# A change to a kernel

A Trainium2 kernel in raw Bass. Each change is traced through the code before it is run; then its result is given, and at the end why.

## The inputs

From the reference program:

~~~python
D_MODEL = 1024
BATCH = 1
SEQ = 256
DEPTH = 2
CHUNK = 64
N_MIXERS = 2
HEAD_SIZE = 64
N_HEADS = D_MODEL // HEAD_SIZE
D_FF = 4 * D_MODEL
CONV_WIDTH = 3
D_DECAY_LORA = 64
D_AAA_LORA = 64
D_MV_LORA = 32
D_GATE_LORA = 160
N_CONV_LAYERS = (DEPTH + 1) // 2
N_RWKV_LAYERS = DEPTH // 2
N_VRES = max(N_RWKV_LAYERS - 1, 0)
N_MOD = 6
NORM_EPS = 1e-6
GN_EPS = 64e-5
Q_BLOCK = 128
HEAD_DIM = 64
A_HEADS = D_MODEL // HEAD_DIM
A_KV_HEADS = 4
IDX_HEADS = 8
IDX_DIM = 64
TOPK_MAX = 256
B_HEADS = D_MODEL // HEAD_DIM
D_FF_2 = 4 * D_MODEL
ROPE_THETA = 10000.0
EPS = 1e-6
N_A = DEPTH // 2
N_B = DEPTH - N_A
A_Q = A_HEADS * HEAD_DIM
A_KV = A_KV_HEADS * HEAD_DIM
A_QI = IDX_HEADS * IDX_DIM
A_IN = A_Q + 2 * A_KV + A_QI + IDX_DIM + IDX_HEADS
A_SPLITS = [A_Q, A_Q + A_KV, A_Q + 2 * A_KV, A_Q + 2 * A_KV + A_QI, A_Q + 2 * A_KV + A_QI + IDX_DIM]
B_QK = B_HEADS * HEAD_DIM
B_KV_IN = 2 * B_QK + B_HEADS
_drawn_inputs = setup_inputs
def setup_inputs(seed=0):
    out = dict(first_inputs(seed))
    for name, value in second_inputs(seed + 1).items():
        if name != "x":
            out[name + "_2"] = value
    return out
def setup_inputs(seed=0):
    import zlib
    import numpy as np
    out = dict(_drawn_inputs(seed))
    spreads = {}
    factors = {'rw_w1': 6.603,
     'rw_w2': 5.769,
     'rw_a0': 2.797,
     'rw_a1': 3.127,
     'rw_a2': 2.884,
     'rw_ln_w': 2.964,
     'rw_ln_b': 4.306,
     'g_kv_2': 29.45,
     'g_attn_b_2': 28.976,
     'g_mlp_2': 4.816,
     'g_final_2': 30.468}
    for name, (base, spread) in spreads.items():
        noise = np.random.default_rng([zlib.crc32(name.encode()), seed]).standard_normal(out[name].shape)
        drawn = base * np.exp(spread * noise) if base else spread * noise
        out[name] = __import__('jax').numpy.asarray(drawn.astype(out[name].dtype))
    for name, factor in factors.items():
        out[name] = (out[name] * factor).astype(out[name].dtype)
    return out
~~~

## The kernel

This version passes the check below. Parts that the changes do not touch are left out, as marked.

~~~python
import itertools
from contextlib import ExitStack
import concourse.bass as bass
import numpy as np
from concourse import mybir
ALU = mybir.AluOpType
ACT = mybir.ActivationFunctionType
F32 = mybir.dt.float32
F32R = mybir.dt.float32r
AX_X = mybir.AxisListType.X
P = 128
SEQ = 256
# ... lines 13 to 19 left out
PAIRS = HEADS // 2
SLOTS = PAIRS // 2
CHUNK = 64
CHUNKS = SEQ // CHUNK
# ... lines 24 to 52 left out
def constant_table():
# ... lines 54 to 81 left out
    tok = np.arange(QT)[None, :, None] * P + i[:, None, None]
# ... lines 83 to 86 left out
def build(nc, A, out):
    with ExitStack() as ctx:
# ... lines 89 to 137 left out
        def c_(name):
            lo, hi = CONST_COLS[name]
            i = max(i for i in range(3) if CONST_AT[i] <= lo)
            return const[i][:, lo - CONST_AT[i]:hi - CONST_AT[i]]
        ident, mean_w, ones_w, head_ones, head_mean, rot_w = (c_(n) for n in ("ident", "mean", "ones", "head_ones", "head_mean", "rot"))
        level_t = c_("level_t").rearrange("p (j q) -> p j q", j=6)
# ... lines 144 to 189 left out
        PACKED = [P, 2, CHUNKS, CHUNK]
        DOUBLE = [P, 2, CHUNKS, 2 * CHUNK]
# ... lines 192 to 202 left out
        v_tok, inv_t, bk_tok = [], [], []
# ... lines 204 to 207 left out
        nb_t, nk_t = ([pair_new(f"{n}{i}", DOUBLE) for i in range(2)] for n in ("nb_t", "nk_t"))
        ar = [scratch_new("ar0", DOUBLE)]
        b_fm, k_fm = (scratch_new(n, PACKED) for n in ("b_fm", "k_fm"))
# ... lines 211 to 213 left out
        n_m = [scratch_new(f"n_m{i}", PACKED) for i in range(2)]
# ... lines 215 to 217 left out
        t1 = at("t1", PACKED, rstd_off)
# ... lines 219 to 249 left out
        acc = [ctx.enter_context(nc.psum_tensor(f"acc{i}", [P, 2, SEQ], F32)) for i in range(4)]
        un_pair = ctx.enter_context(nc.psum_tensor("un", [P, 2, 2, SEQ], F32))
        side_pair = ctx.enter_context(nc.psum_tensor("side", [P, 2, 2, SEQ], F32))
        un = [un_pair[:, i, :, :] for i in range(2)]
# ... lines 254 to 268 left out
        def flat(b):
            return b[:, :, :].rearrange("p a s -> p (a s)")
        def bank4(b):
            return b[:, :, :].rearrange("p a s -> p (a s)").rearrange("p (c q) -> p c q", c=CHUNKS)
# ... lines 273 to 304 left out
        U_RWV = add_dense(A["rw_w_rkv"][0, 2], D)
# ... lines 306 to 330 left out
        BESIDE_SLOT = (U_RWV + 2, U_RWV + 3)
# ... lines 332 to 339 left out
        SLOT_SET = (2, 0, 1, 0)
        SLOT_AR = (0, 1, 2, 0)
# ... lines 342 to 372 left out
        hi_made, lo_made, unit_done, un_free = (sem(n) for n in ("hi_made", "lo_made", "unit_done", "un_free"))
# ... lines 374 to 438 left out
        for j in WKV_LEVELS:
            wkv_prepare += [("t1", j, 0), ("t1", j, 1), ("dx", j, 0), ("dx", j, 1)]
        WKV_CHAIN_AFTER = (0, 1, 1, 5, 6, 8, 11, 12, 14, 16, 18, 20)
        wkv_chain = [(step, c, 0) for c in range(CHUNKS) for step in ("rhs", "u", "sy")]
        WKV_STEPS = []
        for n, step in enumerate(wkv_prepare):
            WKV_STEPS.append(step)
# ... lines 446 to 450 left out
        def late(m, j):
            return joined(m, j)[:, :, 1, :]
        def wkv_steps(slot):
            for step, j, q in WKV_STEPS:
                chain_step = step in ("rhs", "u", "sy")
                if 0 <= slot - chain_step < SLOTS:
                    yield step, slot - chain_step, j, q
        HEAD = (slice(0, HD), slice(HD, P))
        def pair_banks(b, p):
            if b == 0 and p == 1:
                return acc[2], acc[3]
            return (acc[0], acc[1]) if p < (PAIRS_BESIDE if b else A_BESIDE) else (un[0], un[1])
        four_banks = (acc[3], acc[2], acc[3], un[0])
        def two_pairs(b, at_=0):
            return flat(b)[:, at_:at_ + P].rearrange("p (q s) -> p q s", q=2)
        def half_bank(b, at_):
            return flat(b)[:, 2 * P * at_:2 * P * (at_ + 1)].rearrange("p (c q) -> p c q", c=CHUNKS)
# ... lines 468 to 474 left out
        def _(sp):
            def load_unit(u):
                if u >= NSTAGE:
                    sp.wait_ge(lo_made, 2 * (u - NSTAGE + 1))
                if u == BESIDE_SLOT[0] + NSTAGE:
                    sp.wait_ge(sem("y_done"), CHUNKS)
                if u == BESIDE_SLOT[1] + NSTAGE:
# ... lines 482 to 551 left out
        g_done, v_done, gk_done, tok_done, tok_out, inv_ready, lak_ready, chain_input = (
            sem(n) for n in ("g_done", "v_done", "gk_done", "tok_done", "tok_out", "inv_ready", "lak_ready", "chain_input"))
        nm_ready, t1_done, t1_out, dx_done = (sem(n) for n in ("nm_ready", "t1_done", "t1_out", "dx_done"))
# ... lines 555 to 569 left out
        def _(pool):
# ... lines 571 to 573 left out
            def link(ins):
                count[0] += 1
                ins.then_inc(chain, 1)
                pool.wait_ge(chain, count[0])
# ... lines 578 to 589 left out
            def build_bk(s):
# ... lines 591 to 594 left out
                G.tensor_tensor(b_fm[:].rearrange("p q c s -> p (q c s)"), rw_a[:, t, :].rearrange("p q s -> p (q s)"),
# ... lines 596 to 598 left out
            def build_ar(s):
                if s == 2:
                    pool.wait_ge(lo_made, 2 * (BESIDE_SLOT[1] + 1))
# ... lines 602 to 604 left out
                m, nkk, wc = packed(ar[SLOT_AR[s]][:]), in_chunks(rw_kk[:, t, :]), in_chunks(w_cum[:])
                G.tensor_copy(m[:, :, 0:1], nkk[:, :, 0:1])
                G.tensor_tensor(m[:, :, 1:CHUNK], nkk[:, :, 1:CHUNK], wc[:, :, 0:CHUNK - 1], ALU.mult)
                link(G.tensor_tensor(m[:, :, CHUNK:2 * CHUNK], in_chunks(rw_r[:, t, :]), wc, ALU.mult))
# ... lines 609 to 625 left out
                G.tensor_tensor(rw_v[:, t, :], rw_v[:, t, :], g_wkv[:, t, :], ALU.mult).then_inc(bonus_gated, 1)
            def group_add(j):
                pool.wait_ge(scaled, j + 1)
                pool.wait_ge(bonus_gated, j + 1)
                t = slice(*GN_GROUPS[j])
                G.tensor_tensor(rw_k[:, t, :], rw_k[:, t, :], rw_v[:, t, :], ALU.add).then_inc(group_done, 1)
            pool.wait_ge(const_mid_in, 16)
            for s in range(SLOTS):
# ... lines 634 to 647 stand in the diff
                if s >= 2:
                    group_gate(s - 2)
                    group_add(s - 2)
                gate_products(s)
            group_weigh(2)
            group_gate(2)
            group_gate(3)
            group_add(2)
# ... lines 656 to 658 left out
            for r in range(N_ROPE):
# ... lines 660 to 665 left out
                if r in (ROPE_K, ROPE_Q, ROPE_Q + 1):
                    u = U_QA + 1 + r - ROPE_K
                    pool.wait_ge(rope_done, r + 1)
                    pool.wait_ge(lo_made, 2 * u)
                    for s in range(2):
# ... lines 671 to 673 left out
                        ins.then_inc(lo_made, 1)
# ... lines 675 to 683 left out
        def _(act):
            A_ = nc.scalar.activation
            def split_half(u, s):
# ... lines 687 to 694 left out
                if u == U_F:
                    A_(four_of(w_hi[u % 2], half), four_times(stage[u % NSTAGE], half), ACT.Copy).then_inc(hi_made, 1)
                    return
                A_(w_hi[u % 2][:, half, 0:n], stage[u % NSTAGE][:, half, 0:n], ACT.Copy).then_inc(hi_made, 1)
# ... lines 699 to 703 left out
            def link(ins):
                count[0] += 1
                ins.then_inc(chain, 1)
                act.wait_ge(chain, count[0])
# ... lines 708 to 726 left out
            def scale_high(n, a):
                if n in TURNED:
                    act.wait_ge(rms_ready, QT * n + a + 1)
                    A_(x_piece(xs_of(n), a, 1), x_piece(x, a, 1), ACT.Copy, scale=rms[:, a:a + 1]).then_inc(xs_high_made, 1)
# ... lines 731 to 768 left out
            def tiles_high(n, tiles, dst, gain_):
                for t in tiles:
# ... lines 771 to 773 left out
                    elif dst is z_hi:
                        act.wait_ge(h_lo_made, H_BASE[n] + h_lows(n, t if t < 4 else t + 2))
                    A_(dst[:, t, :], raw_tile(t), ACT.Copy, scale=gain_[:, t:t + 1]).then_inc(h_hi_made, 1)
# ... lines 777 to 804 left out
            def norm_split(n, gain_, shift, later=None, between=None):
                base = H_BASE[n]
                for t in range(KT):
# ... lines 808 to 815 left out
                    A_(h_hi[:, t, :], tmp[:, t, :], ACT.Copy).then_inc(h_hi_made, 1)
                if later is not None:
                    split(later)
            def row_copy(r, low, high):
                act.wait_ge(row_done, r + 1)
                A_(gate_rows[r][:, 0:HALF], flat(low), ACT.Copy)
                A_(gate_rows[r][:, HALF:D], flat(high), ACT.Copy).then_inc(row_out, 1)
            def z_split(zc, j):
                act.wait_ge(zf_ready, zf_count(zc))
                A_(z_hi[:, 2 * j:2 * j + 2, :], zf[zc % 2][:], ACT.Copy).then_inc(z_hi_made, 1)
            def evac(u, v, dst, scale=1.0):
                act.wait_ge(unit_done, u + 1)
                A_(dst, un[v % 2][:], ACT.Copy, scale=scale).then_inc(un_free, 1)
            def mlp(m, n_next, gain_next=None):
                u, v, zc = U_MLP[m], V_MLP[m], Z_MLP[m]
                for g in range(GROUPS):
                    for j in range(UPD):
                        uu = u + 2 * UPD * g + j
                        if m == 0:
                            act.wait_ge(unit_done, uu + 1)
                            A_(relu_b[j % 2][:], un[(v + j) % 2][:], ACT.Relu).then_inc(relu_ready, 1)
                        else:
                            act.wait_ge(unit_done, uu + 1)
                            A_(up_sum[j % 2][:], up_pair[j % 2][:, :, 1, :], ACT.Copy).then_inc(low_copied, 1)
# ... lines 840 to 850 left out
                        if g == 0 and m >= 2:
# ... lines 852 to 855 left out
                            elif j == 2:
# ... lines 857 to 862 left out
                    elif n_next in DEFERRED:
# ... lines 864 to 866 left out
            def copy_set(i):
# ... lines 868 to 876 left out
                A_(ada_row[i % 2][:], ada_sums(i)[:, i % 2, :], ACT.Copy).then_inc(ada_copied, 1)
# ... lines 878 to 885 left out
            for j in range(12):
# ... lines 887 to 893 left out
                if j == 9:
                    row_copy(0, acc[0], acc[1])
# ... lines 896 to 899 left out
            def mix_split(m):
                act.wait_ge(mix_ready, m + 1)
                A_(mix_dst[m // KT][:, m % KT, :], mixf[:, m % 4, :], ACT.Copy).then_inc(mix_hi, 1)
# ... lines 903 to 909 left out
            def wkv_build(s):
                if s:
                    act.wait_ge(built, s)
                t = slice(2 * s, 2 * s + 2)
                A_(w_cum[:], rw_c[:, t, :], ACT.Exp, scale=-DECAY).then_inc(exp_ready, 1)
                A_(w_inv[:], rw_c[:, t, :], ACT.Exp, scale=DECAY).then_inc(exp_ready, 1)
            def lora1_outs():
                act.wait_ge(lora1_done, 1)
                A_(lora_tok[:, :, 0:RD], side_row[:, :, 0:RD], ACT.Tanh).then_inc(lora1_out, 1)
                A_(lora_tok[:, :, RD:P], side_row[:, :, RD:P], ACT.Copy).then_inc(lora1_out, 1)
# ... lines 920 to 922 left out
            def lora1_turned_out():
                act.wait_ge(lora1_turned, 1)
                A_(lora_h[:, 0:2, :], stat_ps[:, :, :], ACT.Copy).then_inc(lora1_out, 1)
                A_(lora_h[:, 2, :], misc[:, 0, :], ACT.Copy).then_inc(lora1_out, 1)
            def lora2_outs(half):
                for n in range(4):
# ... lines 929 to 931 left out
                    A_(rw_a[:, t, :], acc[n // 2][:, n % 2, :], ACT.Sigmoid, bias=vecT[:, VEC_A0 + t:VEC_A0 + t + 1]).then_inc(lora2_out, 1)
                    A_(rw_c[:, t, :], acc[2 + n // 2][:, n % 2, :], ACT.Sigmoid, bias=vecT[:, VEC_W0 + t:VEC_W0 + t + 1]).then_inc(lora2_out, 1)
# ... lines 934 to 944 left out
            for j in range(8):
# ... lines 946 to 964 left out
                if j == 7:
# ... lines 966 to 968 left out
                    wkv_build(0)
                    inverse_norms(1)
            evac(U_RWV, V_RKV + 8, rw_v[:, 0:2, :])
            for k in range(4):
                act.wait_ge(lora2_done, 4 + k + 1)
                A_(g_wkv[:, 2 * k:2 * k + 2, :], acc[k][:], ACT.Copy).then_inc(lora2_out, 1)
            split(U_RWV + 2)
            evac(U_RWV + 1, V_RKV + 9, rw_v[:, 2:4, :])
            chunk_ends = rw_c[:].rearrange("p (t two) (c s) -> p two t c s", two=2, c=CHUNKS)[:, :, :, :, CHUNK - 1]
# ... lines 978 to 981 left out
            def cross_operands(s, half):
                if half == 0:
                    act.wait_ge(built, s + 1)
                    if s == 0:
                        act.wait_ge(lo_made, 2 * (BESIDE_SLOT[1] + 1))
                    if s >= 2:
                        act.wait_ge(y_done, CHUNKS * (s - 1))
                A_(ar_crossed[s][HEAD[1 - half]], ar[SLOT_AR[s]][HEAD[half], 1, :, :], ACT.Copy).then_inc(chain_input, 1)
            def value_evac(j, bank):
                act.wait_ge(unit_done, U_RWV + j + 1)
                act.wait_ge(sem("rw_ready"), 2)
                A_(rw_v[:, 2 * j:2 * j + 2, :], bank[:], ACT.Copy).then_inc(un_free, 1)
            def beside_steps(slot, n):
# ... lines 995 to 1005 left out
                if slot < SLOTS and n in CROSSED_AT[min(slot, 1)]:
                    cross_operands(slot, CROSSED_AT[min(slot, 1)].index(n))
            def rw_split(j):
# ... lines 1009 to 1012 left out
                act.wait_ge(y_done, CHUNKS * (SLOTS - 1 if j < 2 else SLOTS))
                A_(z_hi[:, 2 * j:2 * j + 2, :], rw_k[:, 2 * j:2 * j + 2, :], ACT.Copy).then_inc(z_hi_made, 1)
            def group_step(step, j):
                t = slice(*GN_GROUPS[j])
                if step == "high":
                    rw_split(j)
                elif step == "square":
                    act.wait_ge(y_out, CHUNKS * (j + 1))
                    A_(rw_kk[:, t, :], y_wkv[:, t, :], ACT.Square).then_inc(ycsq_ready, 1)
                elif step == "ln":
                    act.wait_ge(gn_var_done, j + 1)
                    link(A_(rw_kk[:, t, :], gn_bank[:, :, :], ACT.Ln, bias=eps_group))
                elif step == "exp":
                    link(A_(rw_kk[:, t, :], rw_kk[:, t, :], ACT.Exp, scale=-0.5))
                elif step == "square_root":
                    A_(rw_r[:, t, :], rw_kk[:, t, :], ACT.Square).then_inc(gv_root, 1)
                else:
                    act.wait_ge(bonus_ready, j + 1)
                    for t in (2 * j, 2 * j + 1):
                        ins = A_(rw_v[:, t, :], rw_v[:, t, :], ACT.Identity, bias=vecT[:, VEC_LNB + t:VEC_LNB + t + 1])
                    ins.then_inc(bonus_shifted, 1)
# ... lines 1034 to 1051 stand in the diff
                    elif step == "u":
                        if 0 < j < CHUNKS - 1:
                            act.wait_ge(state_ready, (CHUNKS - 1) * s + j)
                            for m in range(2):
                                ins = A_(state_kept[:, m, :], state[(j - 1) % 2][:, m, :], ACT.Copy, scale=w_end[:, 2 * s + m, j:j + 1])
                            ins.then_inc(kept_ready, 1)
                        act.wait_ge(u_done, CHUNKS * s + j + 1)
                        A_(wkv_u[:], two_pairs(stat_ps, P), ACT.Copy).then_inc(u_out, 1)
# ... lines 1060 to 1085 left out
            def pair_scale(b, p):
                act.wait_ge(sum_ready, b + p + 1)
                for o in range(2):
                    m = pair_probs[p % 2][:, o, QUERY[0]]
                    ins = A_(m, m, ACT.Copy, scale=pair_stat[p % 2][:, 2, 0, o:o + 1])
                ins.then_inc(p0_ready, 1)
            def pair_turned_out(b, p):
# ... lines 1093 to 1095 left out
                for o in range(2):
                    ins = A_(pair_turned[:, o, :, :], flat((stat_ps, misc)[o])[:, 0:3 * P].rearrange("p (c q) -> p c q", c=3), ACT.Copy)
                ins.then_inc(pt_out, 1)
            def four_high(b, j):
                act.wait_ge(pv_done, b + 2 * j + 2)
                A_(z_hi[:, 2 * j:2 * j + 2, :], four_banks[j][:], ACT.Copy).then_inc(z_hi_made, 1)
            def rope_load(u, v, r, n, scale=1.0):
# ... lines 1103 to 1105 left out
                A_(rope_in[r % 2][:, 0:n, :], un[v % 2][:, 0:n, :], ACT.Copy, scale=scale).then_inc(un_free, 1)
            rope_load(U_KI, V_A, ROPE_KI, 1)
            split(U_KI + 2)
            for j in range(2):
                rope_load(U_QI + j, V_A + 1 + j, ROPE_QI + j, 2)
                if j == 1:
                    act.wait_ge(rope_done, ROPE_KI + 1)
                    A_(ki_fm[HD:P, 0, :], ki_fm[0:HD, 0, :], ACT.Copy).then_inc(ki_copied, 1)
                split(U_QI + j + 2)
            rope_load(U_KA, V_A + 3, ROPE_K, 2)
            def score_relus(qt):
                act.wait_ge(score_done, qt + 1)
                for n in range(IDX_HEADS // 2):
# ... lines 1119 to 1121 left out
                    A_(score_r[n % 2][:, :, 0:KEYS[qt]], acc[n][:, :, 0:KEYS[qt]], ACT.Relu).then_inc(score_relu, 1)
# ... lines 1123 to 1127 left out
            for a in range(QT):
                ins = A_(vA_tok[:, a, :], un[(V_A + 4) % 2][:, a, :], ACT.Copy, scale=rms_both[:, a:a + 1])
# ... lines 1130 to 1137 left out
            for o, src in enumerate(HEAD):
                for to in HEAD:
                    A_(by_tile[to, :, o, :], kA_fm[src, :, :], ACT.Copy).then_inc(kdup_ready, 1)
# ... lines 1141 to 1173 left out
            A_(root_row, flat(acc[0])[:, 0:SEQ], ACT.Copy).then_inc(root_row_out, 1)
# ... lines 1175 to 1179 left out
            def value_out(m):
# ... lines 1181 to 1184 left out
                for a in range(QT):
                    ins = A_(vB_tok[:, a, UC * j:UC * (j + 1)], un[(V_B + m) % 2][:, a, :], ACT.Copy, scale=rms[:, a:a + 1])
                ins.then_inc(un_free, 1)
            for m in range(1, B_BESIDE - 1):
                split(U_F + m + 2)
                if m in (3, 4):
                    for r in range(4):
                        act.wait_ge(f_bcast, m - 2)
                        A_(cum_k[:, 8 * (m - 3) + 2 * r:8 * (m - 3) + 2 * r + 2, :], acc[r][:], ACT.Copy).then_inc(cumk_ready, 1)
# ... lines 1194 to 1220 left out
        def _(dve):
# ... lines 1222 to 1224 left out
            def link(ins):
                count[0] += 1
                ins.then_inc(chain, 1)
                dve.wait_ge(chain, count[0])
            def split_half(u, s):
# ... lines 1230 to 1234 left out
                if u == U_F:
                    V.tensor_tensor(four_of(w_lo[u % 2], half), four_times(stage[u % NSTAGE], half), four_of(w_hi[u % 2], half).bitcast(F32),
                                    ALU.subtract).then_inc(lo_made, 1)
                    return
                V.tensor_tensor(w_lo[u % 2][:, half, 0:n], stage[u % NSTAGE][:, half, 0:n], w_hi[u % 2][:, half, 0:n].bitcast(F32),
                                ALU.subtract).then_inc(lo_made, 1)
# ... lines 1241 to 1450 left out
            V.tensor_copy(vecT[:], flat(un[0])[:, 0:N_VEC]).then_inc(un_free, 1)
# ... lines 1452 to 1496 left out
            for j in range(12):
# ... lines 1498 to 1500 left out
                else:
# ... lines 1502 to 1505 left out
                    V.tensor_tensor(u_pad[:, t0:t0 + 2, 2:PADT], un[(V_CONV + j) % 2][:], tmp[:, t0:t0 + 2, :], ALU.mult).then_inc(un_free, 1)
# ... lines 1507 to 1575 left out
            for j in range(8):
# ... lines 1577 to 1587 left out
                if j == 5:
                    dve.wait_ge(lora2_out, 16)
                    dve.wait_ge(const_mid_in, 16)
                    for t in range(KT):
                        ins = V.tensor_tensor_scan(rw_c[:, t, :], c_("resets"), rw_c[:, t, :], 0.0, ALU.mult, ALU.add)
                    ins.then_inc(cum_ready, 1)
                if j == 6:
                    for k in range(4):
                        dve.wait_ge(ss_done, k + 1)
                        V.tensor_scalar(tmp[:, 2 * k:2 * k + 2, :], acc[k][:], 1e-24, None, ALU.max).then_inc(ss_ready, 1)
# ... lines 1598 to 1602 left out
            first_ar, nkk, wc = ar[0][:].rearrange("p q c s -> p (q c) s"), by_chunk(rw_kk[:, 0:2, :]), by_chunk(w_cum[:])
            V.tensor_tensor(b_fm[:].rearrange("p q c s -> p (q c) s"), by_chunk(rw_a[:, 0:2, :]), by_chunk(w_inv[:]), ALU.mult)
            V.tensor_tensor(k_fm[:].rearrange("p q c s -> p (q c) s"), by_chunk(rw_k[:, 0:2, :]), by_chunk(w_inv[:]), ALU.mult)
            V.tensor_copy(first_ar[:, :, 0:1], nkk[:, :, 0:1])
            V.tensor_tensor(first_ar[:, :, 1:CHUNK], nkk[:, :, 1:CHUNK], wc[:, :, 0:CHUNK - 1], ALU.mult)
            link(V.tensor_tensor(first_ar[:, :, CHUNK:2 * CHUNK], by_chunk(rw_r[:, 0:2, :]), wc, ALU.mult))
# ... lines 1609 to 1611 left out
            dve.wait_ge(lo_made, 2 * (BESIDE_SLOT[0] + 1))
# ... lines 1613 to 1623 left out
            bc4 = lambda m, n: m.unsqueeze(1).to_broadcast([P, n, m.shape[-1]])
# ... lines 1625 to 1629 left out
            def group_step(step, j):
                t = slice(*GN_GROUPS[j])
                s, r = rw_a[:, t, :], rw_kk[:, t, :]
                if step == "low":
                    rw_split(j)
                elif step == "bonus":
                    dve.wait_ge(bonus_done, j + 1)
                    V.tensor_tensor(rw_v[:, t, :], bonus_bank[:, :, :], rw_v[:, t, :], ALU.mult).then_inc(bonus_ready, 1)
                elif step == "add_eps":
                    dve.wait_ge(gv_root, j + 1)
                    V.scalar_tensor_tensor(out=s, in0=gn_bank[:, :, :], scalar=GN_EPS, in1=rw_r[:, t, :], op0=ALU.add, op1=ALU.mult).then_inc(eps_added, 1)
                elif step == "root":
# ... lines 1642 to 1646 left out
            def keep_y(s, c):
                dve.wait_ge(y_done, CHUNKS * s + c + 1)
                cols = slice(CHUNK * c, CHUNK * (c + 1))
                V.tensor_copy(y_wkv[:, 2 * s, cols], two_pairs(misc, P)[:, 0, :])
                for rows, to in zip(HEAD, HEAD[::-1]):
                    ins = V.tensor_copy(y_wkv[to, 2 * s + 1, cols], two_pairs(misc, P)[rows, 1, :])
                ins.then_inc(y_out, 1)
            for slot in range(SLOTS + 1):
                for n, (step, s, j, q) in enumerate(wkv_steps(slot)):
                    xt, xn = inv_t[SLOT_SET[s]][:, q, :, :], inv_x[:, q, :, :]
                    if step == "gram":
                        dve.wait_ge(g_done, s + 1)
                        raw_n = acc[q][:, :, :].rearrange("p a s -> p (a s)").rearrange("p (c q) -> p c q", c=CHUNKS)
# ... lines 1660 to 1678 stand in the diff
                            k = (CHUNKS - 1) * s + c
                            if c:
                                dve.wait_ge(kept_ready, (CHUNKS - 2) * s + c)
                            dve.wait_ge(s_done, k + 1)
                            for m in range(2):
                                last, new_s = w_end[:, 2 * s + m, c:c + 1], two_pairs(misc)[:, m, :]
                                if c == 0:
# ... lines 1686 to 1692 left out
                    elif step == "u" and j:
# ... lines 1694 to 1712 left out
            def rope(r, n, dst, bank=misc):
                dve.wait_ge(rot_done, r + 1)
                link(V.tensor_tensor(dst, bank[:, 0:n, :], bc4(sin_root, n), ALU.mult))
                dve.wait_ge(cos_done, r + 1)
                V.tensor_tensor(dst, dst, rope_c[:, 0:n, :], ALU.add).then_inc(rope_done, 1)
            def pair_sums(b, p):
# ... lines 1719 to 1721 left out
                for o in range(2):
                    y, lg = flat(pair_banks(b, p)[o]), pair_logit[p % 2][:, o, :]
# ... lines 1724 to 1777 left out
            V.tensor_tensor(sin_root, c_("sin"), flat(acc[0])[:, 0:SEQ], ALU.mult)
            V.tensor_tensor(cos_root, c_("cos"), flat(acc[0])[:, 0:SEQ], ALU.mult).then_inc(tables_made, 1)
# ... lines 1780 to 1794 left out
            def rope_query(j):
                rope(ROPE_Q + j, 2, q_fm[:, 2 * j:2 * j + 2, :], un[(V_A + 5 + j) % 2])
# ... lines 1797 to 1802 left out
            for p in range(PAIRS):
# ... lines 1804 to 1818 left out
                if p == 2:
                    dve.wait_ge(lo_made, 2 * (U_QA + 4))
# ... lines 1821 to 1832 left out
            V.tensor_tensor(f_z[:], un[V_B % 2][:, 0, :], root_row, ALU.mult).then_inc(un_free, 1)
# ... lines 1834 to 1844 left out
            def query_key_out(m):
                dve.wait_ge(unit_done, U_F + m + 1)
                dve.wait_ge(un_free, freed(V_B + m - 1))
                y, r = un[(V_B + m) % 2][:], bc4(root_row, 2)
# ... lines 1849 to 1882 left out
        def _(pe):
# ... lines 1884 to 1891 left out
            def unit(u, bank, xs, ready=None, tokens=False, first=True, last=True, kts=range(KT)):
                xh, xl = xs
                wh, wl = w_hi[u % 2], w_lo[u % 2]
                for kt in kts:
                    if kt % (KT // 2) == 0:
                        pe.wait_ge(lo_made, 2 * u + kt // (KT // 2) + 1)
# ... lines 1898 to 1909 left out
            def up_unit(u, pair, ready=None):
                wh, wl = w_hi[u % 2], w_lo[u % 2]
                for kt in range(KT):
                    if kt % (KT // 2) == 0:
                        pe.wait_ge(lo_made, 2 * u + kt // (KT // 2) + 1)
# ... lines 1915 to 1923 left out
            def wide_unit(u, j, ready=None, first=True, last=True, blocks=range(QT), rows=range(KT // 2)):
                h, k = j // 2, j % 2
                wh, wl = w_hi_wide[u % 2], w_lo_wide[u % 2]
                for a in blocks:
                    y, q = flat(acc[2 * h + a]), slice(P * a, P * a + P)
                    for i in rows:
                        kt = KT // 2 * k + i
                        if a == 0:
                            if i % 2 == 0:
                                pe.wait_ge(lo_made, 2 * u + i // 2 + 1)
# ... lines 1934 to 2051 left out
            def mlp(m, n):
                u, v, zc = U_MLP[m], V_MLP[m], Z_MLP[m]
                for g in range(GROUPS):
                    for j in range(UPD):
                        ready = h_ready(n) if g == 0 and j == 0 else None
                        if m == 0:
                            free_bank(v + UPD * g + j)
                            unit(u + 2 * UPD * g + j, un[(v + j) % 2], (h_hi, h_lo), ready)
# ... lines 2060 to 2080 left out
            flat0 = flat(un[0])
# ... lines 2082 to 2089 left out
            unread(un[(V_CONV + 1) % 2], 5)
            for j in range(12):
                free_bank(V_CONV + j)
                unit(U_CONV_IN + j, un[(V_CONV + j) % 2], (h_hi, h_lo), h_ready(N_CONV) if j == 0 else None)
                ada_piece(S_CONV + j)
                if j == 9:
                    pe.wait_ge(ada_added, 3)
                    row_of_columns(0, mods[0][:, 16:24], acc[0], acc[1])
# ... lines 2098 to 2129 left out
            def lora2_products(half):
# ... lines 2131 to 2135 left out
                for n in range(4):
                    t = 4 * half + n
                    MM(acc[n // 2][:, n % 2, :], lora_a2[RD:RD + RA, P * t:P * t + P], lora_h[RD:RD + RA, 0, :], start=True, stop=True)
                    ins = MM(acc[2 + n // 2][:, n % 2, :], lora_w2[0:RD, P * t:P * t + P], lora_h[0:RD, 0, :], start=True, stop=True)
# ... lines 2140 to 2147 left out
            for j in range(10):
# ... lines 2149 to 2151 left out
                unit(U_RWK + j, un[(V_RKV + j) % 2], ((h_hi, h_lo), (z_hi, z_lo), (h_hi, h_lo))[j // 4],
# ... lines 2153 to 2157 left out
                if j == 6:
                    pe.wait_ge(lora2_out, 16)
                    pe.wait_ge(const_mid_in, 16)
                    for k in range(4):
                        pe.wait_ge(kksq_ready, k + 1)
                        for m in range(2):
                            ins = MM(acc[k][:, m, :], head_ones, tmp[:, 2 * k + m, :], start=True, stop=True)
                        ins.then_inc(ss_done, 1)
                if j == 8:
                    for t in range(KT):
                        if t % 2 == 0:
                            pe.wait_ge(ss_ready, t // 2 + 1)
                        MM(acc[t // 2][:, t % 2, :], lora_g2a[:, P * t:P * t + P], lora_h[:, 1, :], start=(t % 2 == 0), stop=False, skip_group_check=True)
                    for t in (0, 2, 4, 6, 1, 3, 5, 7):
                        rows = slice(32 * (t // 2), 32 * (t // 2) + 32)
                        ins = MM(acc[t // 2][:, t % 2, :], lora_g2b[rows, t % 2, :], lora_h[rows, 2, :], start=False, stop=True, skip_group_check=True)
# ... lines 2174 to 2186 left out
            def group_step(step, j):
                if step == "bonus":
                    if j < 2:
                        pe.wait_ge(tok_out, 4 * (j + 2) + 4)
# ... lines 2191 to 2196 left out
                if j < 2:
                    pe.wait_ge(tok_out, 4 * (j + 2) + 3)
# ... lines 2199 to 2209 left out
            def by_head(out_, lhs, rhs, start=True, stop=True, cross=False):
                for rows, to in zip(HEAD, HEAD[::-1] if cross else HEAD):
                    ins = MM(out_[to], lhs[rows], rhs[rows], start=start, stop=stop, skip_group_check=True)
                return ins
            def last_of_y(i, c):
                for m in range(2):
                    ins = by_head(two_pairs(misc, P)[:, m, :], wkv_u[:, m, :], nb_t[i][:, m, c, CHUNK:2 * CHUNK], start=False)
                ins.then_inc(y_done, 1)
            for slot in range(SLOTS + 1):
                for n, (step, s, j, q) in enumerate(wkv_steps(slot)):
                    i, k_, r_ = s % 2, SLOT_SET[s], SLOT_AR[s]
                    if step in ("gram", "tok", "t1", "dx"):
                        xt, xn = inv_t[k_][:, q, :, :], inv_x[:, q, :, :]
                    if step == "gram":
# ... lines 2224 to 2246 stand in the diff
                            ins.then_inc(gk_done, 1)
                    elif step == "tok":
                        if q == 0:
                            pe.wait_ge(tok_out, 4 * s + 2)
                        for c in range(CHUNKS):
                            for m in range(2):
                                ins = by_head(half_bank(un[m], q)[:, c, :], (b_fm, k_fm)[q][:, m, c, :], eye, cross=m == 1)
                        if q:
                            ins.then_inc(tok_done, 1)
                    elif step == "t1":
                        pe.wait_ge(inv_ready, 12 * s + 2 * (j - 1) + q + 1)
                        if j > 1:
                            pe.wait_ge(nm_ready, 8 * s + 2 * (j - 2) + q + 1)
                        for c in range(CHUNKS):
# ... lines 2261 to 2271 stand in the diff
                        before = state[(c - 1) % 2]
                        ar_of = (ar[r_][:, 0, c, :], ar_crossed[s][:, c, :])
                        rhs_, u_, s_, y_ = two_pairs(stat_ps), two_pairs(stat_ps, P), two_pairs(misc), two_pairs(misc, P)
                        if step == "rhs":
                            if c == 0:
                                pe.wait_ge(inv_ready, 12 * s + 12)
                                pe.wait_ge(tok_out, 4 * s + 4)
                                pe.wait_ge(lak_ready, 2 * s + 2)
                                pe.wait_ge(un_free, freed(V_RKV + 11))
                            for m in range(2):
                                ins = by_head(rhs_[:, m, :], nk_t[i][:, m, c, 0:CHUNK], v_tok[k_][:, m, c, :], start=(m == 0), stop=(c == 0))
                            if c:
                                pe.wait_ge(state_ready, (CHUNKS - 1) * s + c)
                                if c == 1:
                                    pe.wait_ge(chain_input, 3 + 2 * s + 2)
                                for m in range(2):
                                    ins = by_head(rhs_[:, m, :], ar_of[m][:, 0:CHUNK], before[:, m, :], start=False)
                            ins.then_inc(rhs_done, 1)
                            if c:
                                last_of_y(i, c - 1)
                        elif step == "u":
                            pe.wait_ge(rhs_out, k + 1)
                            for m in range(2):
                                ins = by_head(u_[:, m, :], inv_t[k_][:, m, c, :], wkv_rhs[:, m, :])
                            ins.then_inc(u_done, 1)
                        else:
                            if k:
                                pe.wait_ge(y_out, k)
                            if c < CHUNKS - 1:
                                for m in range(2):
                                    by_head(s_[:, m, :], bk_tok[k_][:, m, 1, c, :], v_tok[k_][:, m, c, :], start=(m == 0), stop=False)
                            for m in range(2):
                                by_head(y_[:, m, :], v_tok[k_][:, m, c, :], nk_t[i][:, m, c, CHUNK:2 * CHUNK],
                                        start=(m == 0 and c == CHUNKS - 1), stop=False)
                                if c:
                                    by_head(y_[:, m, :], before[:, m, :], ar_of[m][:, CHUNK:2 * CHUNK], start=False, stop=False)
                            pe.wait_ge(u_out, k + 1)
                            if c < CHUNKS - 1:
                                for m in range(2):
                                    ins = by_head(s_[:, m, :], bk_tok[k_][:, m, 0, c, :], wkv_u[:, m, :], start=False)
# ... lines 2312 to 2318 left out
                    if slot == SLOTS:
# ... lines 2320 to 2330 left out
            unread(un[V_MLP[1] % 2], 2)
# ... lines 2332 to 2339 left out
            def pair_products(b, p, q_, k_):
                if p and (b or p > 1):
                    pe.wait_ge(logits_read, b + p)
                for qt in range(QT):
                    for o, rows in enumerate(HEAD):
                        ins = MM(flat(pair_banks(b, p)[o])[:, QUERY[qt]], q_[rows, P * qt:P * qt + P], k_[rows, 0:KEYS[qt]], start=True, stop=True)
                ins.then_inc(qk_done, 1)
            def pair_turns(b, p):
# ... lines 2348 to 2351 left out
                for o in range(2):
                    for n in range(PACK // P):
                        ins = nc.tensor.transpose(flat((stat_ps, misc)[o])[:, P * n:P * n + P], pair_probs[p % 2][:, o, P * n:P * n + P], ident)
# ... lines 2355 to 2370 left out
            def a_unit(k, tokens=False):
# ... lines 2372 to 2374 left out
                unit(U_KI + k, un[(V_A + k) % 2], h_tiles, tokens=tokens)
            def index_scores(qt):
# ... lines 2377 to 2381 left out
                for h in range(IDX_HEADS):
                    lo = HD * (h % 2)
                    ins = MM(acc[2 * (h // 4) + h % 2][:, h // 2 % 2, 0:KEYS[qt]], qi_fm[lo:lo + HD, h // 2, P * qt:P * qt + P],
                             ki_fm[lo:lo + HD, 0, 0:KEYS[qt]], start=True, stop=True)
                ins.then_inc(score_done, 1)
            def a_half(k, n, tokens=False):
# ... lines 2388 to 2391 left out
                unit(U_KI + k, un[(V_A + k) % 2], h_tiles, tokens=tokens, kts=HALVES[n])
            def rot_query(j):
                v = V_A + 5 + j
                pe.wait_ge(un_free, freed(v))
                MM(un[v % 2][:], rot_w, rope_in[(ROPE_Q + j) % 2][:], start=True, stop=True).then_inc(rot_done, 1)
# ... lines 2397 to 2401 left out
            pe.wait_ge(lo_made, 2 * U_KI + 2)
            wh, wl = w_hi[U_KI % 2], w_lo[U_KI % 2]
            bank = un[V_A % 2]
# ... lines 2405 to 2471 left out
            def b_unit(m, kts=range(KT)):
# ... lines 2473 to 2476 left out
                unit(U_F + m, un[(V_B + m) % 2], (z_hi, z_lo) if m <= UPD else h_tiles, other, tokens=tokens, kts=kts)
# ... lines 2478 to 2492 left out
            pe.wait_ge(lo_made, 2 * U_F + 2)
# ... lines 2494 to 2561 left out
~~~

## The check

Each version is built for the chip and then run in the instruction-level simulator with its race detector on. The run must end, and the outputs must be finite and agree with the reference within bounds. A version can fail by a data race, a semaphore race, a deadlock, NaN or inf, wrong values, a read of memory that it has not written, or a refusal by the build. The simulator fills memory that was never written with NaN and refuses most reads of bytes that still belong to an earlier tile.

## Change 1, to the kernel above

~~~diff
--- before.py
+++ after.py
@@ -634,14 +634,14 @@
                 for j in WKV_LEVELS[1:]:
                     for q in range(2):
                         if j == 2:
-                            pool.wait_ge(inv_ready, 12 * s + q + 1)
+                            pool.wait_ge(tok_out, 4 * s + q + 1)
                         else:
                             pool.wait_ge(t1_done, 10 * s + 2 * (j - 3) + q + 1)
                         G.tensor_tensor(n_m[(j - 1) % 2][:, q, :, :], nb_t[s % 2][:, q, :, 0:CHUNK],
                                         level_t[:, j, :].unsqueeze(1).to_broadcast([P, CHUNKS, CHUNK]), ALU.mult).then_inc(nm_ready, 1)
-                    if j == (2 if s else 4) and s + 1 < SLOTS:
+                    if j == (3 if s else 4) and s + 1 < SLOTS:
                         build_bk(s + 1)
-                    if j == (3 if s else 5) and s + 1 < SLOTS:
+                    if j == (4 if s else 5) and s + 1 < SLOTS:
                         build_ar(s + 1)
                     if j == 4 and s >= 2:
                         group_weigh(s - 2)
@@ -1034,18 +1034,21 @@
             for slot in range(SLOTS + 1):
                 for n, (step, s, j, q) in enumerate(wkv_steps(slot)):
                     if step == "gram":
-                        act.wait_ge(v_done, s + 1)
-                        act.wait_ge(lo_made, 2 * (BESIDE_SLOT[0] + 1))
-                        A_(v_tok[SLOT_SET[s]][:, q, :, :], half_bank(un[q], 1), ACT.Copy).then_inc(tok_out, 1)
-                    elif step == "tok":
-                        if q == 1 and s + 1 < SLOTS:
-                            wkv_build(s + 1)
+                        if q == 0:
+                            act.wait_ge(v_done, s + 1)
+                            act.wait_ge(lo_made, 2 * (BESIDE_SLOT[0] + 1))
+                            for m in range(2):
+                                A_(v_tok[SLOT_SET[s]][:, m, :, :], half_bank(un[m], 1), ACT.Copy)
+                            act.wait_ge(g_done, s + 1)
+                        A_(nb_t[s % 2][:, q, :, 0:CHUNK], bank4(acc[q])[:, :, 0:CHUNK], ACT.Copy).then_inc(tok_out, 1)
                     elif step == "t1":
                         act.wait_ge(t1_done, 10 * s + 2 * (j - 1) + q + 1)
                         A_(t1[:, q, :, :], half_bank(acc[q], 0), ACT.Copy).then_inc(t1_out, 1)
                         if j == 1:
                             act.wait_ge(tok_done, s + 1)
                             A_(bk_tok[SLOT_SET[s]][:, q, :, :, :].rearrange("p b c s -> p (b c s)"), flat(un[q]), ACT.Copy).then_inc(tok_out, 1)
+                            if q == 1 and s + 1 < SLOTS:
+                                wkv_build(s + 1)
                     elif step == "rhs":
                         act.wait_ge(rhs_done, CHUNKS * s + j + 1)
                         A_(wkv_rhs[:], two_pairs(stat_ps), ACT.Copy).then_inc(rhs_out, 1)
@@ -1660,19 +1663,19 @@
                         V.tensor_tensor(xt, raw_n[:, :, 0:CHUNK], bc4(level_t[:, 0, :], CHUNKS), ALU.mult)
                         link(V.tensor_tensor(n_m[0][:, q, :, :], raw_n[:, :, 0:CHUNK], bc4(level_t[:, 1, :], CHUNKS), ALU.mult))
                         V.tensor_tensor(xt, xt, bc4(eye, CHUNKS), ALU.add)
-                        link(V.tensor_tensor(nb_t[s % 2][:, q, :, :], raw_n, bc4(c_("masks"), CHUNKS), ALU.mult))
+                        link(V.tensor_tensor(nb_t[s % 2][:, q, :, CHUNK:2 * CHUNK], raw_n[:, :, CHUNK:2 * CHUNK], bc4(c_("masks")[:, CHUNK:2 * CHUNK], CHUNKS), ALU.mult))
                         V.transpose(in_line(xn), in_line(xt)).then_inc(inv_ready, 1)
-                    elif step == "tok":
-                        dve.wait_ge(gk_done, s + 1)
-                        V.tensor_tensor(nk_t[s % 2][:, q, :, :], bank4(acc[2 + q]), bc4(c_("masks"), CHUNKS), ALU.mult).then_inc(lak_ready, 1)
                     elif step == "dx":
                         dve.wait_ge(dx_done, 10 * s + 2 * (j - 1) + q + 1)
                         x_ = late(in_line(xt), j)
-                        ins = V.tensor_tensor(x_, late(flat(acc[2 + q])[:, 2 * P:4 * P], j), x_, ALU.add)
+                        ins = V.tensor_tensor(x_, late(flat(acc[q if j == 1 else 2 + q])[:, 2 * P:4 * P], j), x_, ALU.add)
                         if j < WKV_LEVELS[-1]:
                             link(ins)
                             ins = V.transpose(in_line(xn), in_line(xt))
                         ins.then_inc(inv_ready, 1)
+                        if j == 1:
+                            dve.wait_ge(gk_done, s + 1)
+                            V.tensor_tensor(nk_t[s % 2][:, q, :, :], bank4(acc[2 + q]), bc4(c_("masks"), CHUNKS), ALU.mult).then_inc(lak_ready, 1)
                     elif step == "sy":
                         c = j
                         if c < CHUNKS - 1:
@@ -2224,23 +2227,22 @@
                         if q == 0:
                             pe.wait_ge(built, s + 1)
                             pe.wait_ge(const_mid_in, 16)
-                            if s:
-                                pe.wait_ge(t1_out, 10 * s)
                             pe.wait_ge(tok_out, 4 * s)
                             if s == SLOTS - 1:
                                 pe.wait_ge(eps_added, s - 2)
                                 pe.wait_ge(bonus_ready, s - 2)
-                            for c in range(CHUNKS):
-                                for m in range(2):
-                                    ins = by_head(bank4(acc[m])[:, c, :], b_fm[:, m, c, :], ar[r_][:, m, c, :], cross=m == 1)
-                            ins.then_inc(g_done, 1)
                             v = rw_v[:, 2 * s:2 * s + 2, :].rearrange("p m (c s) -> p m c s", c=CHUNKS)
                             for c in range(CHUNKS):
                                 for m in range(2):
                                     ins = by_head(half_bank(un[m], 1)[:, c, :], v[:, m, c, :], eye_centered, cross=m == 1)
                             ins.then_inc(v_done, 1)
+                            if s:
+                                pe.wait_ge(inv_ready, 12 * s)
+                            for c in range(CHUNKS):
+                                for m in range(2):
+                                    ins = by_head(bank4(acc[m])[:, c, :], b_fm[:, m, c, :], ar[r_][:, m, c, :], cross=m == 1)
+                            ins.then_inc(g_done, 1)
                         else:
-                            pe.wait_ge(inv_ready, 12 * s)
                             for c in range(CHUNKS):
                                 for m in range(2):
                                     ins = by_head(bank4(acc[2 + m])[:, c, :], k_fm[:, m, c, :], ar[r_][:, m, c, :], cross=m == 1)
@@ -2261,11 +2263,11 @@
                             ins = by_head(half_bank(acc[q], 0)[:, c, :], n_m[(j - 1) % 2][:, q, c, :], xn[:, c, :])
                         ins.then_inc(t1_done, 1)
                     elif step == "dx":
-                        if j == 1:
+                        if j == 2:
                             pe.wait_ge(lak_ready, 2 * s + q + 1)
                         pe.wait_ge(t1_out, 10 * s + 2 * (j - 1) + q + 1)
                         for c in range(CHUNKS):
-                            ins = by_head(late(half_bank(acc[2 + q], 1)[:, c, :], j), t1[:, q, c, :], late(xt[:, c, :], j))
+                            ins = by_head(late(half_bank(acc[q if j == 1 else 2 + q], 1)[:, c, :], j), t1[:, q, c, :], late(xt[:, c, :], j))
                         ins.then_inc(dx_done, 1)
                     else:
                         c, k = j, CHUNKS * s + j
~~~

### Trace

1. Hunks, in order.
   - Pool: the j == 2 gate becomes `tok_out` 4s+q+1; `build_bk` and `build_ar` move one level later for s ≥ 1.
   - ACT gram: both `v_tok` copies run at q = 0, then a `g_done` wait, then the low half of `nb_t` is copied raw from acc[q]. `wkv_build(s + 1)` moves into t1, j = 1, q = 1.
   - DVE gram: only the high half of `nb_t` is written. `nk_t` moves from "tok" to after dx j = 1. That dx reads acc[q].
   - PE gram: v goes before g; `t1_out` 10s is removed; `inv_ready` 12s moves ahead of g.
   - PE dx: j = 1 writes acc[q] half 1; the `lak_ready` wait moves to j = 2.

2. `tok_out` counts. Gram still gives two increments and t1 j = 1 two more, so slot s covers 4s+1 to 4s+4. For s = 0, values 1 and 2 now mean that `nb_t` low q is written; 3 and 4 mean `bk_tok`. For s = 3 they are 13 to 16. Does `v_tok` still have a guard? Its reader, rhs at c = 0, waits for 4s+4, after both copies in ACT's FIFO. PE "tok" waits for 4s+2, after both reads of un[m] half 1. Only ACT increments in the printed lines, so no wait is met by a stranger.

3. Raw low half: does anyone need it masked? The printed readers are Pool, which multiplies by `level_t[:, j, :]`, and `last_of_y`, which takes only CHUNK:2*CHUNK. DVE already forms levels 0 and 1 from unmasked `raw_n` with the same constants, so levels 2 to 5 now follow the same form. The constant's body is left out, but a level inside the strict triangle makes the extra mask redundant. Shapes agree: [P, 4, 64] out of `bank4(acc[q])[:, :, 0:CHUNK]`, and the mask slice [P, 64] broadcasts to 4 chunks. ACT reads fp32 PSUM and writes SBUF, which is legal.

4. Pool's read at j = 2 follows ACT's write through 4s+q+1; levels 3 to 5 come later on Pool with the same bytes already seen. Overwriting n_m[1] needs the previous slot's t1 j = 4 finished: ACT passed `g_done` s+1, and PE issued g after `inv_ready` 12s, which needs dx j = 5 of slot s-1. Matmuls complete in program order. For s = 0 there is no earlier user in this loop. That also orders ACT's write of `nb_t[s % 2]` after Pool's reads from slot s-2, because t1 waited for `nm_ready`.

5. Removed `t1_out` 10s: ACT's last t1 read of acc[q] must precede g. DVE's `inv_ready` 12s follows `dx_done` 10s, and PE's dx waited for `t1_out` up to 10s. For s = 1 this is 12 against 10, so it is covered. The old DVE reads of acc[2+q] are covered by the same 12s before gk, which comes later on PE.

6. t1 j = 1 writes acc[q] half 0. DVE's gram read is covered by `inv_ready` 12s+q+1. What of ACT's new read of acc[q]? t1 carries no wait on it directly. The prepare list appends t1/dx after the earlier entries; the opening entries are left out, but ACT's `bk_tok` copy and PE's "tok" order put tok first. At tok q = 0 PE executes `pe.wait_ge(tok_out, 4 * s + 2)`, which covers both ACT reads. That closes the write-against-read pair.

7. dx j = 1 into acc[q] half 1. It shares a bank with t1's half 0, so ACT's read of t1 could collide. PE waits for `t1_out` 10s+q+1 first: 1 and 2 for s = 0, 31 and 32 for s = 3. DVE then reads after `dx_done` 10s+q+1. The next writer, t1 j = 2, waits for `inv_ready` 12s+2+q+1, incremented by the transpose behind the linked add. Both sides use the same conditional bank. These are single start=True products, so cleared bits destroy no open group.

8. `nk_t` moved. DVE waits for `gk_done` s+1, set at PE gram q = 1, ahead of every dx. acc[2+q] is next written by dx j = 2, behind `lak_ready` 2s+q+1. rhs of slot s waits for 2s+2, in the next slot's trip. The old `nk_t[s % 2]` contents served chain s-2, which PE issued before this gk. No cycle appears: dx j = 1 on PE no longer needs `lak_ready`, and DVE increments `inv_ready` before waiting for `gk_done`.

9. v before g: un[m] is guarded by `tok_out` 4s, and in the last slot by `eps_added` 1 and `bonus_ready` 1, which stay above both groups. No wait stood between g and v, so v loses no input guard in the printed lines. ACT's early `v_tok` q = 1 copy overwrites set 0 in slot 3; chain 1 used it in slot 2, ahead of v on PE.

10. Could the moved builds deadlock? `wkv_build(s + 1)` waits for `built` s+1, already required by gram s. It comes after t1(1,1) and `tok_done`, neither of which needs Pool's next build. For s ≥ 1 Pool makes its level 3 products, then `build_bk(s + 1)`, then level 4; the exps need only level 1. For s = 1, `build_ar(2)` waits for `lo_made` of BESIDE_SLOT[1], which ACT's `cross_operands(0, 0)` also waits for. The internal waits of `build_bk` are left out; it now runs later, which only eases an overwrite of `b_fm`.

11. New simultaneous access: after `g_done` s+1, DVE reads acc[q] for `raw_n`, and ACT reads the low half of the same acc[q] for `nb_t`. Nothing orders them. The Trainium skill's page on PSUM says that reads by two engines in one bank and quadrant at once raise a collision on hardware, reads against reads included. Does it fail this check? The check is a simulator with a race detector; reads alone change no bytes, but a bank-conflict rule could count them. The printed lines do not decide it. Elsewhere ACT copies `flat(acc[0])[:, 0:SEQ]` into `root_row` and DVE reads those columns for `sin_root`, but the waits between are left out, so this proves nothing. The risk stays open.

12. The two writers of `nb_t`, ACT on columns 0:64 and DVE on 64:128 of each chunk, touch disjoint bytes. PE's reads of the high half come under the later `inv_ready` 12s+12.

13. Weighing: counts, bank reuse, masks and order all close. The riskiest new access is the unordered ACT and DVE reading of acc[q]; the write side is closed by `pe.wait_ge(tok_out, 4 * s + 2)`. If a failure came first it would be that bank conflict at slot 0's gram. The forecast is a pass, with that reservation.

Verdict before the run: it passes the check (chance of passing: 77 in 100).

### Result

The version failed with a data race.

~~~text
PsumBankConflict: PSUM bank conflict (core 0): DVE READ(acc0) and the earlier Activation READ(acc0) both use PSUM bank 0, partitions 0-31, and nothing orders them: the earlier instruction is Activation instruction #311 and engine DVE is only synchronized with Activation instructions through #305.
Prior Instruction I-1571 : ACT Activation wait:S[g_done]>=1 out=[dt.float32@nb_t0_133_set:[[1024, 128], [128, 4], [1, 64]]] in=[dt.float32@acc0_set:[[512, 128], [128, 4], [1, 64]], 0, 1, 0] func=ActivationFunctionType.Copy  update:S[tok_out]++1
Current Instruction I-4066 : DVE TensorTensor wait:S[g_done]>=1 out=[dt.float32@inv_t2_189_set:[[512, 128], [1, 256]]] in=[dt.float32@acc0_set:[[512, 128], [128, 4], [1, 64]], dt.float32@const1_64_set+256:[[1152, 128], [0, 4], [1, 64]]] op=AluOpType.mult 
~~~

## Trying a fix

Step 11 found this: Activation #311, behind `g_done` 1, copies acc0 into `nb_t0`; DVE's `xt` product reads acc0 behind `g_done` 1 too, synchronized only through #305. DVE must wait for `tok_out` 4s+q+1, which the copy already increments, before its first read.

~~~diff
--- before.py
+++ after.py
@@ -1660,4 +1660,5 @@
                     if step == "gram":
                         dve.wait_ge(g_done, s + 1)
+                        dve.wait_ge(tok_out, 4 * s + q + 1)
                         raw_n = acc[q][:, :, :].rearrange("p a s -> p (a s)").rearrange("p (c q) -> p c q", c=CHUNKS)
                         V.tensor_tensor(xt, raw_n[:, :, 0:CHUNK], bc4(level_t[:, 0, :], CHUNKS), ALU.mult)
~~~

Both `raw_n` reads of acc[q] now follow ACT's copy of that bank, for each q and slot. ACT's gram copies need `v_done`, `lo_made`, `g_done` and ACT's earlier steps, none of which needs DVE's gram of the same q, so no cycle shows. Later reads of acc[q] alternate through `t1_out`, `dx_done` and `inv_ready`. The remaining risk is a second fault hidden behind this early stop, in the moved builds or left-out beside steps. Chance of passing: 85 in 100.

The patched version passed the check.

The pass confirms that ordering ACT's copy of `acc[q]` before DVE's reads removes the conflict; the patched version was not run on a chip. The forecast's "Both `raw_n` reads" is wrong: three products read `raw_n`, and all three follow the new wait. The patch cures the fault by real order. It gives up only DVE's start on a bank before ACT's copy of it; DVE may still read acc[0] while ACT copies acc[1].

## Why change 1 failed

The deciding rule is on the Trainium skill's PSUM page and in the message: two engines may not use one bank and quadrant unordered, reads against reads included. Before the change ACT's gram step read only `half_bank(un[q], 1)`, so DVE was the only reader of `acc[q]` there. On a chip overlapping reads do harm: the page measured error 1004 and wrong data for ScalarE against VectorE reads.

The trace in hindsight. Step 11 found the exact pair, said "Nothing orders them", and then wrote "The printed lines do not decide it". It allowed that a race detector might ignore two reads because they change no bytes, although the page it cited counts reads against reads. The two waits on `g_done` with the same value, ACT's in the hunk and DVE's in the printed kernel, showed the missing order before any run.

The appeal to the `root_row` copy was no evidence either way, as the step itself said. Step 13 rightly closed the write side with `pe.wait_ge(tok_out, 4 * s + 2)`, but it also said that order closes and forecast a pass while the two readers stayed unordered. One `tok_out` wait on DVE was all that the patched version needed. The counts recomputed in steps 2, 5 and 7 hold.

To carry over. When a change gives a second engine a read or write in a PSUM bank and quadrant that another engine already reads or writes, look for a wait, or a chain of waits, that orders the two; a shared wait on the producer's semaphore orders neither against the other.
